# A change to a kernel

A Trainium2 kernel in raw Bass. Each change is traced through the code before it is run; then its result is given, and at the end why.

## The inputs

From the reference program:

~~~python
D_MODEL = 1024
BATCH = 1
SEQ = 256
DEPTH = 1
DEC_BATCH = 1
DEC_SEQ = 512
PAST_LEN = 128
D_REC = 512
N_REC_HEADS = 8
REC_HEAD = D_REC // N_REC_HEADS
CONV_W = 4
CONV_LEFT = 2
LRU_C = 8.0
D_SGU = 512
N_SGU_HEADS = 8
SGU_HEAD = D_SGU // N_SGU_HEADS
CHUNK = 128
D_MIX = D_REC + D_SGU
D_IN = 2 * D_REC + 2 * D_SGU
N_GROUPS = 4
N_EXP_PER_GROUP = 4
N_EXPERTS = N_GROUPS * N_EXP_PER_GROUP
TOP_K = 2
D_EXPERT = 512
D_PLE = 256
EPS = 1e-6
kernel_name = "hymba_style_rglru_sgu_hiermoe_encoder"
~~~

The reference program's inputs, by name, type and shape:

~~~text
x_prompt: float32 [1, 256, 1024]
x_sample: float32 [1, 512, 1024]
p_prompt: float32 [1, 1, 256, 256]
p_sample: float32 [1, 1, 512, 256]
g_mix: float32 [1, 1024]
w_in: float32 [1, 1024, 2048]
conv_w: float32 [1, 4, 512]
conv_b: float32 [1, 512]
lru_w_a: float32 [1, 2, 8, 64, 64]
lru_b_a: float32 [1, 2, 512]
lru_w_x: float32 [1, 2, 8, 64, 64]
lru_b_x: float32 [1, 2, 512]
lru_lambda: float32 [1, 2, 512]
sgu_ln_g: float32 [1, 512]
sgu_ln_b: float32 [1, 512]
sgu_w_s: float32 [1, 8, 128, 128]
sgu_b_s: float32 [1, 8, 128]
g_rec_out: float32 [1, 512]
g_sgu_out: float32 [1, 512]
w_out: float32 [1, 1024, 1024]
g_ffn: float32 [1, 1024]
w_router_group: float32 [1, 1024, 4]
b_router_group: float32 [1, 4]
w_router_expert: float32 [1, 1024, 16]
b_router_expert: float32 [1, 16]
w_exp_gate: float32 [1, 16, 1024, 512]
w_exp_up: float32 [1, 16, 1024, 512]
w_exp_down: float32 [1, 16, 512, 1024]
g_ple: float32 [1, 1024]
w_ple_gate: float32 [1, 1024, 1024]
w_ple_proj: float32 [1, 256, 1024]
g_final: float32 [1024]
~~~

## The kernel

This version passes the check below. Parts that the changes do not touch are left out, as marked.

~~~python
from contextlib import ExitStack
import concourse.bass as bass
from concourse import mybir
F32 = mybir.dt.float32
F32R = mybir.dt.float32r
BF16 = mybir.dt.bfloat16
I32 = mybir.dt.int32
ALU = mybir.AluOpType
ACT = mybir.ActivationFunctionType
AX = mybir.AxisListType
P = 128
D = 1024
KD = D // P
NPROMPT, NSAMPLE = 256, 512
NTOK = NPROMPT + NSAMPLE
# ... lines 16 to 22 left out
NE = NG * NEG
DE = 512
F4 = DE // P
# ... lines 26 to 32 left out
QROWS = P // 4
QG = CAP // QROWS
MAX_OVER = 2 * NTOK // CAP
# ... lines 36 to 41 left out
def hybrid_encoder_kernel(nc, x_prompt, x_sample, p_prompt, p_sample, g_mix, w_in, conv_w, conv_b, lru_w_a,
# ... lines 43 to 49 left out
    def token_rows(prompt, sample, i):
        src, at = (prompt, i) if i < 2 else (sample, i - 2)
        return src[at * P:(at + 1) * P, :]
    with ExitStack() as ctx:
        def sb(name, shape, dt=F32):
            return ctx.enter_context(nc.sbuf_tensor(name, shape, dt))
        def sem(name):
            return ctx.enter_context(nc.semaphore(name))
        big_at = [(nc.sbuf_usable_end - 4 * (6 * 4096 + 3 * NT * D + 5 * NTOK + C4 * NTOK + NH * P)) // 32 * 32]
        def region(name, shape):
            at = big_at[0]
            big_at[0] += 4 * shape[1] * (shape[2] if len(shape) > 2 else 1)
            return (nc.alloc_sbuf_tensor_at(name, shape, F32, offset=at),
                    nc.alloc_sbuf_tensor_at(name + "_r", shape, F32R, offset=at))
# ... lines 64 to 136 left out
        def tiny(n):
            at = taken[0]
            taken[0] += n
            assert taken[0] <= 288
            return small[:, at:at + n]
# ... lines 142 to 144 left out
        at = 0
        for b in range(2):
            moe["xq", b] = regT[:, b * QG * QUARTER:(b + 1) * QG * QUARTER].rearrange("p (a c) -> p a c", a=QG)
            moe["y", b] = regN[:, at:at + D]
            at += D
        for b in range(2):
            moe["y2", b] = regN[0:CAP2, at:at + D]
            at += D
        first_rows = regT[:, 2 * QG * QUARTER:2 * QG * QUARTER + D].rearrange("p (c b) -> p b c", b=KD)
        first_more_rows = moe["y2", 0].rearrange("p (c b) -> p b c", b=KD)
        for b in range(2):
            moe["xT", b] = (regT if b == 0 else regN)[:, at:at + KD * CAP].rearrange("p (k s) -> p k s", k=KD)
# ... lines 157 to 165 left out
        silu = regR[:, 0:QG * P].rearrange("p (a j) -> p a j", a=QG)
        at_hid = F4 * CAP
        hid_hi = regRR[:, at_hid:at_hid + F4 * P].rearrange("p (f s) -> p f s", f=F4)
        hid, hid_lo = (x[:, at_hid + F4 * P:at_hid + 2 * F4 * P].rearrange("p (f s) -> p f s", f=F4) for x in (regR, regRR))
        more_parts = regRR[:, at_hid + 2 * F4 * P:2 * at_hid + at_hid].rearrange("p (f u) -> p f u", f=F4)
        more_hi, more_lo = more_parts[:, :, 0:CAP2], more_parts[:, :, CAP2:2 * CAP2]
        more_hid = regR[:, at_hid + 2 * F4 * P:2 * at_hid + at_hid].rearrange("p (f u) -> p f u", f=F4)[:, :, CAP2:2 * CAP2]
        spare = at + KD * CAP
# ... lines 174 to 182 left out
        bank = [ctx.enter_context(nc.psum_tensor(f"bank{b}", [P, 512], F32)) for b in range(8)]
# ... lines 184 to 224 left out
        gu_full, fourth_full, fifth_full = sem("gu_full"), sem("fourth_full"), sem("fifth_full")
        silu_done, hid_raw, hid_turned, hid_high, hid_done = (sem(x) for x in ("silu_done", "hid_raw", "hid_turned", "hid_high", "hid_done"))
# ... lines 227 to 230 left out
        ylo_drained, yhi_drained = sem("ylo_drained"), sem("yhi_drained")
# ... lines 232 to 271 left out
        number = {name: n for n, (name, _) in enumerate(groups)}
# ... lines 273 to 278 left out
        for name, _ in groups:
# ... lines 280 to 303 left out
        def ps(name):
            return bank[early_bank[name] if name in early_bank else place_in[name] % 8]
# ... lines 306 to 332 left out
        nlam, lab, lexp, lden, ls, ls2, lpoly, sp = (tiny(8) for _ in range(8))
# ... lines 334 to 336 left out
        first = taken[0]
        def tiny(n):
            at = taken[0] - first
            taken[0] += n
            assert at + n <= 5 * NTOK - 2900
            return regR[:, 2900 + at:2900 + at + n]
# ... lines 343 to 345 left out
        gsh, gexp, gone, gcand = (tiny(NT * NG).rearrange("p (i n) -> p i n", i=NT) for _ in range(4))
        el2, one1, one2, ecand = (tiny(NT * NE).rearrange("p (n e) -> p n e", e=NEG) for _ in range(4))
        m1g, m2g, e_idx = tiny(NT * NG), tiny(NT * NG), tiny(NT * NG)
        m1, m2, xe, den = (tiny(NT) for _ in range(4))
        place = [tiny(NT) for _ in range(2)]
        work = [regR[:, j * 160:j * 160 + NT * NE] for j in range(10)]
        oh1, oh2, chose, prefix, rank, slotm, lt = (w.rearrange("p (i e) -> p i e", i=NT) for w in work[:7])
        pick = work[7].rearrange("p (i e) -> p i e", i=NT)
        picks = [work[j].rearrange("p (i e) -> p i e", i=NT) for j in (8, 9)]
        choseb = sb("choseb", [P, NT * NE], BF16)
        first_pick = tiny(NT)
        first_place = regR[:, 1664:1664 + NT * CAP // 2].bitcast(BF16).rearrange("p (i s) -> p i s", i=NT)
        nexp, over, incl, excl, base = (tiny(NE) for _ in range(5))
        oq = regR[:, 1600:1600 + 4 * NE].rearrange("p (q e) -> p q e", q=4)
        ojn = regR[:, 1700:1700 + MAX_OVER * NE].rearrange("p (j e) -> p j e", j=MAX_OVER)
        oj2 = regR[:, 1900:1900 + MAX_OVER * NE].rearrange("p (j e) -> p j e", j=MAX_OVER)
        jexp, jfirst, jcnt = (tiny(MAX_OVER) for _ in range(3))
        T_NUM, T_EXP, T_COUNT = 0, 1, 16
        def yg(n):
# ... lines 365 to 370 stand in the diff
        def split_high(act, unit, loads=16):
            lo, hi = SPLIT[unit]
            act.wait_ge(ring_in[lo], loads)
            for q in range(4):
                c = slice(q * QW, (q + 1) * QW)
                nc.scalar.activation(ringR[:, hi, c], ring[:, lo, c], ACT.Copy).then_inc(hi_ready[unit], 1)
        def split_low(eng, engine, unit):
            lo, hi = SPLIT[unit]
            for q in range(4):
                c = slice(q * QW, (q + 1) * QW)
                eng.wait_ge(hi_ready[unit], q + 1)
                engine.tensor_tensor(ringR[:, lo, c], ring[:, lo, c], ringR[:, hi, c].bitcast(F32), ALU.subtract).then_inc(lo_ready[unit], 1)
        def both_parts(unit):
            return tuple(ringR[:, s, :].rearrange("p (k n) -> p k n", k=KD) for s in reversed(SPLIT[unit]))
        before = {0: 2, 1: 1, 2: 1, 3: 1, 4: 1, 5: 0}
        block = ctx.enter_context(nc.Block())
        @block.sync
        def _(sp):
            def load_in(s, col):
                sp.dma_start(slot3(s), w_in[:, col:col + DR].rearrange("(k p) n -> p k n", p=P)).then_inc(ring_in[s], 16)
            for i in range(NT):
                if i == 2:
                    for half, landed in enumerate((first_half_in, ring_in[0])):
                        sp.dma_start(slot3(0)[:, 4 * half:4 * half + 4, :], w_in[4 * half * P:4 * (half + 1) * P, 0:DR].rearrange("(k p) n -> p k n", p=P)).then_inc(landed, 16)
                sp.dma_start(h[:, i, :], token_rows(x_prompt, x_sample, i)).then_inc(x_in[i], 16)
            for g, src in enumerate((lru_w_a, lru_w_x)):
                for d in range(2):
                    for half in range(2):
                        lo = (half if g == 0 else 1 - half) * HD
                        dst = wbd[lo:lo + HD, (d * 2 + g) * C4 * HD:(d * 2 + g + 1) * C4 * HD].rearrange("i (c j) -> i c j", c=C4)
                        sp.dma_start(dst, src[d].rearrange("(c s) i j -> s i c j", s=2)[half]).then_inc(wbd_in, 16)
# ... lines 402 to 424 left out
            for j in range(4):
                cols = slice(j * 256, (j + 1) * 256)
# ... lines 427 to 443 left out
            def load_weights(s, src, e, waits):
                for sm, value in waits:
                    sp.wait_ge(sm, value)
                w = src[bass.ds(e, 1), :, :].rearrange("a r n -> (a r) n")
                dst = ring[:, s, :].rearrange("p (k n) -> p k n", k=F4) if src is w_exp_down else slot3(s)
# ... lines 449 to 459 left out
            with sp.Fori(1, NE // 2) as i:
                for par in range(2):
                    done = 2 * i + par - 1
                    gu, down = [(gu_full, 2 * done), (fourth_full, done), (fifth_full, done)], [(yhi_full, done), (thi_full, done)]
                    load_expert(par, 2 * i + par, (gu, gu, down))
            sp.wait_ge(routed, 1)
            more = sp.value_load(table[0:1, T_NUM:T_NUM + 1], min_val=0, max_val=MAX_OVER)
            with sp.If(more > 0):
                with sp.Fori(0, more) as j:
                    e = sp.value_load(table[0:1, bass.ds(j + T_EXP, 1)], min_val=0, max_val=NE - 1)
                    gu, down = [(gu_full, 2 * (NE + j)), (fourth_full, NE + j), (fifth_full, NE + j)], [(yhi_full, NE + j), (thi_full, NE + j)]
                    load_expert(0, e, (gu, gu, down))
                sp.wait_ge(yhi_full, NE + more)
                sp.wait_ge(thi_full, NE + more)
                sp.sem_inc(last_over, 1)
            sp.wait_ge(gu_full, 2 * (NE - 1))
            sp.wait_ge(fourth_full, NE - 1)
            sp.wait_ge(fifth_full, NE - 1)
# ... lines 478 to 485 left out
            for done, value, cols in ((fin_norm, NT, slice(0, 512)), (half_norm, 1, slice(512, D))):
                sp.wait_ge(done, value)
# ... lines 488 to 490 left out
        def _(pool):
# ... lines 492 to 533 left out
            nc.gpsimd.tensor_tensor(ringR[:, 0, 0:QW], ring[:, 0, 0:QW], ringR[:, 1, 0:QW].bitcast(F32), ALU.subtract).then_inc(first_low, 1)
# ... lines 535 to 569 left out
            def gather(par, ids, count):
                for a in range(3):
                    gather_group(par, ids(a), a, P)
                with pool.If(count < FEW + 1):
                    gather_group(par, ids(3), 3, NO_ROWS)
                with pool.Else():
                    gather_group(par, ids(3), 3, P)
                with pool.If(count < P + 1):
                    gather_group(par, ids(4), 4, NO_ROWS)
                with pool.Else():
# ... lines 580 to 585 left out
            pool.sem_inc(gather_go, 1)
# ... lines 587 to 589 left out
            pool.sem_inc(gather_go, 1)
# ... lines 591 to 593 left out
            pool.sem_inc(gather_go, 1)
# ... lines 595 to 598 left out
            for r in range(3, NE + 1):
                count = count_of(r)
                pool.wait_ge(x_turned, QG * (r - 2))
                gather(r % 2, ids_of(r), count)
            pool.wait_ge(routed, 1)
            more = pool.value_load(table[0:1, T_NUM:T_NUM + 1], min_val=0, max_val=MAX_OVER)
            with pool.If(more > 0):
                with pool.Fori(0, more) as j:
                    count = count_of(NE + j)
                    pool.wait_ge(x_turned, QG * (NE + j))
                    pool.wait_ge(ids_ready, 4 * QG * (j + 2))
                    pool.sem_inc(gather_go, 1)
                    gather(0, lambda a: overi[:, a:a + 1], count)
            pool.wait_ge(yhi_full, NE + more)
            pool.wait_ge(thi_full, NE + more)
            pool.wait_ge(y_stored[0], 32 * (NE // 2 + more))
            pool.wait_ge(y_stored[1], 32 * (NE // 2))
            pool.wait_ge(slots_ready, 1)
            pool.sem_inc(gather_go, 1)
# ... lines 618 to 634 left out
        def _(pe):
            pe.wait_ge(ones_set, 1)
            pe.wait_ge(g_row_in, 16)
            for j in range(2):
                nc.tensor.matmul(bank[6 + j][:, :], ones_row, g_row[:, j * 512:(j + 1) * 512], start=True, stop=True).then_inc(g_spread, 1)
            pe.wait_ge(consts, 13)
            def transposes(name, parts):
                wait_bank(pe, name)
                at = 0
                for src, n in parts:
                    q = nc.tensor.transpose(ps(name)[:src.shape[1], at:at + n], src, ident[0:n, 0:n])
                    at += n
# ... lines 647 to 652 left out
            def product3(name, out, terms, needs=lambda term: ()):
                wait_bank(pe, name)
                for k, (a, b) in enumerate(terms):
                    for landed, value in needs(k):
                        pe.wait_ge(landed, value)
# ... lines 658 to 697 left out
            def gate_products(c):
                for step in range(4):
                    s, low, high = 1 - step % 2, step // 2, 1 - step // 2
# ... lines 701 to 704 left out
                    gate_quarter(c, low, s, 0, 0)
                    gate_quarter(c, high, s, 0, HD)
                    gate_quarter(c, low, s, 1, 0)
                    q = gate_quarter(c, high, s, 1, HD)
# ... lines 709 to 824 left out
            for out, part in ((bank[5][:, 4 * NE:4 * NE + 2], slice(0, P)), (bank[5][0:CAP2, 4 * NE + 2:4 * NE + 4], slice(P, CAP))):
# ... lines 826 to 832 left out
            def all_ids():
                pe.wait_ge(onehot_ready, 4)
                pairs = [(a, t) for a in range(2) for t in range(NT)]
                for out, part in ((bank[5][:, 0:2 * NE], slice(0, P)), (bank[5][0:CAP2, 2 * NE:4 * NE], slice(P, CAP))):
                    for n, (a, t) in enumerate(pairs):
                        q = nc.tensor.matmul(out, place_of[a][:, t, part], named[a][:, t, :, :].rearrange("p e u -> p (e u)"),
                                             start=(n == 0), stop=(n == len(pairs) - 1))
                q.then_inc(ids_full, 1)
            def over_ids(j):
                pe.wait_ge(onehot_ready, j + 5)
                for t in range(NT):
                    nc.tensor.matmul(bank[5][:, 0:2], onehot[:, t, 0:P], tokid4[:, t, :], start=(t == 0), stop=(t == NT - 1))
                for t in range(NT):
                    q = nc.tensor.matmul(bank[5][0:CAP2, 2:4], onehot[:, t, P:CAP], tokid4[:, t, :], start=(t == 0), stop=(t == NT - 1))
                q.then_inc(ids_full, 1)
            def first_turn(part):
                b = bank[(7, 4, 6)[part]]
                for a in range(4 if part < 2 else KD):
                    if part < 2:
                        k = 4 * part + a
                        q = nc.tensor.transpose(b[:, a * P:(a + 1) * P], first_rows[:, k, :], ident[:])
# ... lines 854 to 865 stand in the diff
                        q = nc.tensor.matmul(out[lo:lo + QROWS], moe["xT", par][:, k, a * QROWS:(a + 1) * QROWS],
                                             ring[:, sg:sg + 2, k * DE + f * P:k * DE + (f + 1) * P],
                                             start=(k == 0), stop=(k == KD - 1), tile_position=(0, lo))
                return q
            def down(out, par, j):
                for f in range(F4):
                    high, low = down_hi[f][j], down_low(par, f, j)
                    x_high, x_low = hid_hi[:, f, :], hid_lo[:, f, :]
                    nc.tensor.matmul(out[:, :], x_high, high, start=(f == 0), stop=False)
                    nc.tensor.matmul(out[:, :], x_high, low, start=False, stop=False)
                    q = nc.tensor.matmul(out[:, :], x_low, high, start=False, stop=(f == F4 - 1))
                return q
            def further_down(out, par, j):
                for f in range(F4):
                    q = nc.tensor.matmul(out[0:2 * CAP2, :], more_parts[:, f, :], down_hi[f][j], start=(f == 0), stop=(f == F4 - 1))
                    if f < F4 - 1:
                        for g in range(2 * f, min(2 * f + 2, F4)):
                            nc.tensor.matmul(out[0:CAP2, :], more_hi[:, g, :], down_low(par, g, j), start=False, stop=False)
                return q
            def one_round(r, par, loads, prev_hidden):
                count = pe.value_load(table[0:1, bass.ds(r + T_COUNT, 1)], min_val=0, max_val=NTOK)
                sg, su, sd = moe_slots(par)
                if prev_hidden is None:
                    pe.wait_ge(t_drained, 3)
                else:
                    pe.wait_ge(x_turned, QG * r)
                pe.wait_ge(ring_in[sg], loads[0])
# ... lines 893 to 923 stand in the diff
            wait_drained(pe, "pp40")
            embed(5, 1, w_pp_early)
            wait_drained(pe, "rank")
            pe.wait_ge(first_in, 16)
            for part, last_there in enumerate(("pp41", "pp50", "pp51")):
                if part == 2:
                    pe.wait_ge(first_more_in, 16)
                wait_drained(pe, last_there)
                first_turn(part)
            pe.wait_ge(counted, 1)
            pe.wait_ge(banks_cleared, 1)
            def main_round(i, par, first):
                r = 2 * i + par
                loads = [16 * (before[s] + 1 + i) for s in moe_slots(par)]
                one_round(r, par, loads, None if first else r - 1)
            def over_round(j):
                pe.wait_ge(x_turned, QG * (NE + 1 + j))
                one_round(NE + j, 0, [16 * (before[s] + 1 + NE // 2 + j) for s in moe_slots(0)], NE - 1 + j)
            main_round(0, 0, True)
            main_round(0, 1, False)
            with pe.Fori(1, NE // 2) as i:
                main_round(i, 0, False)
                main_round(i, 1, False)
            pe.wait_ge(routed, 1)
            more = pe.value_load(table[0:1, T_NUM:T_NUM + 1], min_val=0, max_val=MAX_OVER)
            with pe.If(more > 0):
                with pe.Fori(0, more) as j:
                    pe.wait_ge(ylo_drained, 2 * (NE + j))
                    pe.wait_ge(yhi_drained, 2 * (NE + j))
# ... lines 953 to 958 stand in the diff
                    embed(i, j, w_pp)
            pe.wait_ge(x_turned, QG * (NE + more))
            pe.wait_ge(ids_ready, 4 * QG * (1 + more))
            pe.wait_ge(ylo_drained, 2 * (NE + more))
            pe.wait_ge(yhi_drained, 2 * (NE + more))
            pe.wait_ge(y2_summed, NE + more)
            pe.wait_ge(gathered[1], 16 * QG * (NE // 2))
            for j in range(2):
                embed(2, j, w_pp)
            def turn_h(i):
                pe.wait_ge(moe_added, 2 * (i + 1))
                for j in range(2):
                    transposes(f"n3T{i}{j}", [(h[:, i, (4 * j + a) * P:(4 * j + a + 1) * P], P) for a in range(4)])
            def ple_gate(i, j):
                name, b = f"pg{i}{j}", i % 2
                product3(name, ps(name)[:, :], [([n3T_hi[:, b, k, :], n3T_lo[:, b, k, :]], [x[:, k, :] for x in both_parts(f"pg{j}")]) for k in range(KD)],
                         lambda k: ([(lo_ready[f"pg{j}"], k + 2)] if i == 0 and k % 2 == 0 else []) +
                                   ([drained(f"n3T{i}{k // 4}")] if j == 0 and k % 4 == 0 else []))
            def ple_gate_last(name, at, n):
                b = LAST % 2
                product3(name, ps(name)[:, 0:n], [([n3T_hi[:, b, k, :], n3T_lo[:, b, k, :]], [x[:, k, at - 512:at - 512 + n] for x in both_parts("pg1")])
# ... lines 980 to 990 left out
        def _(act):
            ch = Chain(act, act_seq)
            def sumsq(i, dst, ready, value, done=sumsq_done):
                act.wait_ge(ready, value)
                nc.scalar.activation(ntok[:, i, :], h[:, i, :], ACT.Square, accum_out=dst).then_inc(done, 1)
            def drain(name, out, func=ACT.Identity, view=None, **kw):
                wait_full(act, name)
                nc.scalar.activation(out, ps(name)[:, 0:out.free_size()] if view is None else view, func, **kw).then_inc(act_drained, 1)
            def high_nT(i):
                for j in range(2):
                    name = f"nT{i}{j}"
                    wait_full(act, name)
                    nc.scalar.activation(nT_hi[:, 4 * j:4 * j + 4, i, :], ps(name)[:, :].rearrange("p (k t) -> p k t", k=4),
                                         ACT.Copy).then_inc(nT_high, 1)
# ... lines 1005 to 1016 left out
            def first_split_high(q):
                c = slice(q * QW, (q + 1) * QW)
                act.wait_ge(first_half_in if q < 2 else ring_in[0], 16)
                nc.scalar.activation(ringR[:, 1, c], ring[:, 0, c], ACT.Copy).then_inc(hi_ready["xr"], 1)
# ... lines 1021 to 1053 left out
            for c in range(C4):
# ... lines 1055 to 1060 left out
                for s, (t0, n) in reversed(tuple(enumerate(SEGS))):
# ... lines 1062 to 1089 left out
            for c, s in ys_order:
# ... lines 1091 to 1093 left out
                nc.scalar.activation(ys_hi[:, c, t0:t0 + n], ps(name)[:, 0:n], ACT.Copy,
# ... lines 1095 to 1098 left out
            for c in range(C4):
                nc.scalar.activation(xc_hi[:, c, :], xc[:, c, :], ACT.Copy, scale=chan[:, G_REC + c:G_REC + c + 1]).then_inc(rec_high, 1)
# ... lines 1101 to 1118 left out
                    take_part(i - 2)
                if i >= 1:
                    store_normed(i - 1)
                if i == NT - 1:
                    take_part(NT - 2)
                sumsq(i, ssum[:, NT + i:NT + i + 1], dve_drained, drain_count[f"out{i}1r"])
            take_turned(NT - 1)
            take_inputs(0)
            take_part(NT - 1)
            store_normed(NT - 1)
            take_inputs(1)
            def turned(part, par, t_at, b=bank[4]):
                act.wait_ge(t_full, 3 * t_at + part + 1)
                if part < 2:
                    nc.scalar.activation(moe["xT", par][:, 4 * part:4 * part + 4, 0:P],
                                         b[:, :].rearrange("p (k s) -> p k s", k=4), ACT.Copy).then_inc(t_drained, 1)
# ... lines 1135 to 1167 stand in the diff
                    for j in range(2):
                        nc.scalar.activation(down_hi[f][j], down_part(par, f, j), ACT.Copy).then_inc(down_high_done, 1)
            def y_out(r, par, first, store_count):
                count = act.value_load(table[0:1, bass.ds(r + T_COUNT, 1)], min_val=0, max_val=NTOK)
                act.wait_ge(yhi_full, r + 1)
                if store_count is not None:
                    act.wait_ge(y_stored[par], store_count)
                nc.scalar.activation(moe["y", par][:, 512:D], bank[7][:, :], ACT.Copy).then_inc(yhi_drained, 1)
                act.wait_ge(yhi_drained, 2 * r + 1)
                act.wait_ge(ylo_drained, 2 * r + 1)
                act.sem_inc(store_go, 1)
                with act.If(count < FEW + 1):
                    act.dma_start(y_dram[bass.ds(r * CAP, FEW), :], moe["y", par][0:FEW, :]).then_inc(y_stored[par], 16)
                with act.Else():
                    act.dma_start(y_dram[bass.ds(r * CAP, P), :], moe["y", par]).then_inc(y_stored[par], 16)
                act.wait_ge(thi_full, r + 1)
                nc.scalar.activation(moe["y2", par][:, 512:D], bank[5][0:CAP2, :], ACT.Copy).then_inc(yhi_drained, 1)
                act.wait_ge(yhi_drained, 2 * r + 2)
                act.wait_ge(ylo_drained, 2 * r + 2)
                act.wait_ge(y2_summed, r + 1)
                act.sem_inc(store_go, 1)
                with act.If(count < P + 1):
                    act.dma_start(y_dram[bass.ds(r * CAP + P, NO_ROWS), :], moe["y2", par][0:NO_ROWS, :]).then_inc(y_stored[par], 16)
                with act.Else():
                    act.dma_start(y_dram[bass.ds(r * CAP + P, CAP2), :], moe["y2", par]).then_inc(y_stored[par], 16)
# ... lines 1193 to 1199 stand in the diff
            for part in range(3):
                turned(part, 0, 0, bank[(7, 4, 6)[part]])
            act.wait_ge(route_max, 1)
            nc.scalar.activation(gexp, gsh, ACT.Exp).then_inc(route_exp, 1)
            nc.scalar.activation(xe, m2, ACT.Exp).then_inc(route_exp, 1)
            act.wait_ge(slots_ready, 1)
            main_round(0, 0, True)
            main_round(0, 1, False)
            with act.Fori(1, NE // 2) as i:
                main_round(i, 0, False)
                main_round(i, 1, False)
            more = act.value_load(table[0:1, T_NUM:T_NUM + 1], min_val=0, max_val=MAX_OVER)
# ... lines 1212 to 1218 stand in the diff
            def split_gate_high(unit):
                lo, hi = SPLIT[unit]
                act.wait_ge(ring_in[lo], ple_loads)
                for k in range(KD):
                    c = slice(k * DR, (k + 1) * DR)
                    nc.scalar.activation(ringR[:, hi, c], ring[:, lo, c], ACT.Copy,
                                         scale=chan[:, G_PLE + k:G_PLE + k + 1]).then_inc(hi_ready[unit], 1)
            def high_n3T(i):
                for j in range(2):
                    name = f"n3T{i}{j}"
                    wait_full(act, name)
                    nc.scalar.activation(n3T_hi[:, i % 2, 4 * j:4 * j + 4, :], ps(name)[:, :].rearrange("p (k t) -> p k t", k=4),
                                         ACT.Copy).then_inc(n3T_high, 1)
            def ple_sumsq(t):
                sumsq(t, ssum[:, 2 * NT + t:2 * NT + t + 1], moe_added, 2 * (t + 1))
            act.wait_ge(thi_full, NE + more)
            ple_loads = 16 * (1 + NE // 2 + more + 1)
# ... lines 1236 to 1241 left out
            act.wait_ge(y_stored[0], 32 * (NE // 2 + more))
# ... lines 1243 to 1260 left out
            def last_gate(part):
                name, at, n = last_parts[part]
# ... lines 1263 to 1265 left out
                nc.scalar.activation(sig[:, at // 512, at % 512:at % 512 + n], ps(name)[:, 0:n], ACT.Sigmoid,
                                     scale=rstd[:, 3 * NT - 1:3 * NT]).then_inc(act_drained, 1)
            def last_sumsq(part):
                name, at, n = last_parts[part]
                act.wait_ge(h_ready, 2 * LAST + part + 1)
                nc.scalar.activation(yg_buf[0][:, at:at + n], h[:, LAST, at:at + n], ACT.Square, accum_out=part_sum[:, part:part + 1]).then_inc(part_sumsq, 1)
# ... lines 1272 to 1279 left out
            nc.scalar.activation(ntok[:, LAST, 512:D], ntok[:, LAST, 512:D], ACT.Copy, scale=frstd[:, LAST:NT]).then_inc(half_norm, 1)
        @block.vector
        def _(dve):
# ... lines 1283 to 1293 left out
            def low_nT(i):
                for j in range(2):
                    dve.wait_ge(nT_high, 2 * i + j + 1)
                    drain(f"nT{i}{j}", lambda b: V.tensor_tensor(nT_lo[:, 4 * j:4 * j + 4, i, :], b[:, :].rearrange("p (k t) -> p k t", k=4),
                                                                 nT_hi[:, 4 * j:4 * j + 4, i, :].bitcast(F32), ALU.subtract))
# ... lines 1299 to 1306 left out
            for j in range(2):
                dve.wait_ge(g_spread, j + 1)
                V.tensor_copy(gB[:, j * 512:(j + 1) * 512], bank[6 + j][:, :]).then_inc(g_copied, 1)
# ... lines 1310 to 1313 left out
            for q in range(1, 4):
                c = slice(q * QW, (q + 1) * QW)
                dve.wait_ge(hi_ready["xr"], q + 1)
                V.tensor_tensor(ringR[:, 0, c], ring[:, 0, c], ringR[:, 1, c].bitcast(F32), ALU.subtract).then_inc(lo_ready["xr"], 1)
            drain("par", lambda b: V.tensor_copy(chan[:, :], b[:, 0:NPAR]))
# ... lines 1319 to 1344 left out
            def v_normalised(i):
# ... lines 1346 to 1348 left out
                link(V.tensor_scalar(v, v, mv[:, 2 * i:2 * i + 1], lrstd[:, i:i + 1], ALU.subtract, ALU.mult))
# ... lines 1350 to 1358 left out
            for c in range(C4):
# ... lines 1360 to 1370 left out
                for d in range(2):
                    dve.wait_ge(rec_mult, 2 * c + d + 1)
                    link(V.tensor_tensor(TI[d], TI[d], TR[d], ALU.mult))
                    for t0, n in SEGS:
                        way = slice(t0, t0 + n) if d == 0 else slice(t0 + n - 1, t0 - 1 if t0 else None, -1)
# ... lines 1376 to 1393 left out
            for at, (c, s) in enumerate(ys_order):
                t0, n = ((0, 512), (512, 256))[s]
                dve.wait_ge(ys_high, at + 1)
                drain(f"ysT{c}{s}", lambda b: V.scalar_tensor_tensor(out=ys_lo[:, c, t0:t0 + n], in0=b[:, 0:n], scalar=chan[:, G_SGU + c:G_SGU + c + 1],
                                                                     in1=ys_hi[:, c, t0:t0 + n].bitcast(F32), op0=ALU.mult, op1=ALU.subtract))
# ... lines 1399 to 1402 left out
            for c in range(C4):
                dve.wait_ge(rec_high, c + 1)
                V.scalar_tensor_tensor(out=xc_lo[:, c, :], in0=xc[:, c, :], scalar=chan[:, G_REC + c:G_REC + c + 1],
                                       in1=xc_hi[:, c, :].bitcast(F32), op0=ALU.mult, op1=ALU.subtract).then_inc(rec_g, 1)
# ... lines 1407 to 1466 left out
            post(V.tensor_tensor(gsh, glog, gmax.unsqueeze(2).to_broadcast(groups4), ALU.subtract))
# ... lines 1468 to 1481 left out
            def places_of(x, a):
                return x[a * QROWS:(a + 1) * QROWS, 0] if a < 4 else x[0:QROWS, 1]
# ... lines 1484 to 1495 left out
            V.tensor_reduce(first_f[:, 0:1], bank[5][:, 4 * NE:4 * NE + 2], AX.X, ALU.add).then_inc(first_sum, 1)
            V.tensor_reduce(first_f[0:CAP2, 1:2], bank[5][0:CAP2, 4 * NE + 2:4 * NE + 4], AX.X, ALU.add).then_inc(first_sum, 1)
# ... lines 1498 to 1512 left out
            V.tensor_reduce(idsf[:, 0, 1:NE], bank[5][:, 2:2 * NE].rearrange("p (e u) -> p e u", u=2), AX.X, ALU.add).then_inc(ids_sum, 1)
            V.tensor_reduce(idsf[0:CAP2, 1, 1:NE], bank[5][0:CAP2, 2 * NE + 2:4 * NE].rearrange("p (e u) -> p e u", u=2),
                            AX.X, ALU.add).then_inc(ids_sum, 1)
            dve.wait_ge(ids_sum, 2)
            for a in range(QG):
                for q in range(4):
                    V.tensor_scalar(idsi[q * QROWS:(q + 1) * QROWS, a, 1:NE], places_of(idsf, a)[:, 1:NE], float(q), None, ALU.add).then_inc(ids_ready, 1)
# ... lines 1520 to 1524 left out
            V.tensor_tensor(m2, m2, m1, ALU.subtract).then_inc(route_max, 1)
# ... lines 1526 to 1530 left out
            def take_ids(j, gathered_before):
                dve.wait_ge(ids_full, j + 2)
                dve.wait_ge(gathered[0], gathered_before)
                V.tensor_reduce(overf[:, 0:1], bank[5][:, 0:2], AX.X, ALU.add).then_inc(ids_sum, 1)
                V.tensor_reduce(overf[0:CAP2, 1:2], bank[5][0:CAP2, 2:4], AX.X, ALU.add).then_inc(ids_sum, 1)
                dve.wait_ge(ids_sum, 2 * (j + 2))
                for a in range(QG):
                    places = overf[a * QROWS:(a + 1) * QROWS, 0:1] if a < 4 else overf[0:QROWS, 1:2]
                    for q in range(4):
                        V.tensor_scalar(overi[q * QROWS:(q + 1) * QROWS, a:a + 1], places, float(q), None, ALU.add).then_inc(ids_ready, 1)
            def turn_rows(par, landed):
                dve.wait_ge(gathered[par], landed)
                for a in range(QG):
                    V.transpose(moe["xT", par][:, :, a * QROWS:(a + 1) * QROWS],
                                moe["xq", par][:, a, :].rearrange("p (c b) -> p b c", b=KD)).then_inc(x_turned, 1)
            wait_drained(dve, "pT11")
            post(V.memset(bank[5][0:CAP2, 4 * NE:], 0.0))
            V.memset(bank[5][CAP2:2 * CAP2, 2 * NE:], 0.0).then_inc(banks_cleared, 1)
# ... lines 1549 to 1553 left out
            link(V.tensor_tensor(excl, incl, over, ALU.subtract))
# ... lines 1555 to 1563 left out
            link(V.tensor_tensor(jfirst, iotaj, jfirst, ALU.subtract))
            link(V.tensor_scalar(offs[:], jfirst, 1.0, float(CAP), ALU.add, ALU.mult))
            link(V.tensor_tensor(jcnt, jcnt, offs[:], ALU.subtract))
# ... lines 1567 to 1570 left out
            V.tensor_copy(table[:, T_COUNT + NE:T_COUNT + NROUND], jcnt).then_inc(routed, 1)
            dve.wait_ge(route_exp, 2)
            link(V.tensor_reduce(gsum, gexp, AX.X, ALU.add))
            link(V.tensor_scalar(den, xe, 1.0, None, ALU.add))
            link(V.tensor_tensor(den, den, gsum, ALU.mult))
            link(V.reciprocal(wt1, den))
            link(V.tensor_tensor(wt2, wt1, xe, ALU.mult))
            link(V.tensor_scalar(base, excl, float(CAP), float((NE - 1) * CAP), ALU.mult, ALU.add))
            link(V.tensor_scalar(lt, rank, float(CAP), None, ALU.is_lt))
            bE = lambda a: a.unsqueeze(1).to_broadcast([P, NT, NE])
            link(V.tensor_scalar(slotm, bE(iota16[:]), float(CAP), None, ALU.mult))
            link(V.tensor_tensor(slotm, slotm, bE(base), ALU.subtract))
            link(V.tensor_tensor(slotm, slotm, lt, ALU.mult))
            link(V.tensor_tensor(slotm, slotm, bE(base), ALU.add))
            link(V.tensor_tensor(slotm, slotm, rank, ALU.add))
            for a, oh in enumerate((oh1, oh2)):
                link(V.tensor_tensor(pick, oh, slotm, ALU.mult))
# ... lines 1588 to 1612 stand in the diff
                        dve.wait_ge(down_high_done, 8 * r + 2 * f + j + 1)
                        V.tensor_tensor(down_low(par, f, j), down_part(par, f, j), down_hi[f][j].bitcast(F32), ALU.subtract).then_inc(down_low_done, 1)
            def y_out(r, par, store_count):
                dve.wait_ge(ylo_full, r + 1)
                if store_count is not None:
                    dve.wait_ge(y_stored[par], store_count)
                V.tensor_copy(moe["y", par][:, 0:512], bank[6][:, :]).then_inc(ylo_drained, 1)
                dve.wait_ge(tlo_full, r + 1)
                low, high = moe["y2", par][:, 0:512], moe["y2", par][:, 512:D]
                V.tensor_copy(low, bank[4][0:CAP2, :]).then_inc(y2_part, 1)
                dve.wait_ge(y2_part, r + 1)
                V.tensor_tensor(low, bank[4][CAP2:2 * CAP2, :], low, ALU.add).then_inc(ylo_drained, 1)
                dve.wait_ge(yhi_drained, 2 * r + 2)
                V.tensor_tensor(high, bank[5][CAP2:2 * CAP2, :], high, ALU.add).then_inc(y2_summed, 1)
            dve.wait_ge(routed, 1)
# ... lines 1628 to 1637 stand in the diff
            with dve.Fori(1, NE // 2) as i:
                for par in range(2):
                    main_round(i, par)
            more = dve.value_load(table[0:1, T_NUM:T_NUM + 1], min_val=0, max_val=MAX_OVER)
            with dve.If(more > 0):
                with dve.Fori(0, more) as j:
                    e = dve.value_load(table[0:1, bass.ds(j + T_EXP, 1)], min_val=0, max_val=NE - 1)
                    dve.wait_ge(ids_full, j + 1)
                    V.tensor_scalar(iota_o, iota[:], offs[:, bass.ds(j, 1)], None, ALU.add).then_inc(ramp_ready, 1)
                    dve.wait_ge(ramp_ready, j + 1)
                    make_onehot(j, e, iota_o)
# ... lines 1649 to 1657 stand in the diff
                dve.wait_ge(gF_in, 16)
                V.scalar_tensor_tensor(out=ntok[:, i, :], in0=h[:, i, :], scalar=frstd[:, i:i + 1], in1=gF,
                                       op0=ALU.mult, op1=ALU.mult).then_inc(fin_norm, 1)
            def split_gate_low(unit):
                lo, hi = SPLIT[unit]
                for k in range(KD):
                    c = slice(k * DR, (k + 1) * DR)
                    dve.wait_ge(hi_ready[unit], k + 1)
                    V.scalar_tensor_tensor(out=ringR[:, lo, c], in0=ring[:, lo, c], scalar=chan[:, G_PLE + k:G_PLE + k + 1],
                                           in1=ringR[:, hi, c].bitcast(F32), op0=ALU.mult, op1=ALU.subtract).then_inc(lo_ready[unit], 1)
            def add_experts(t):
                for a, wt in enumerate((wt1, wt2)):
                    n = 2 * t + a
                    hs = h[:, t, :]
                    dve.wait_ge(yg_in[n % NYG], 16 * (n // NYG + 1))
                    V.scalar_tensor_tensor(out=hs, in0=yg(n), scalar=wt[:, t:t + 1], in1=hs,
                                           op0=ALU.mult, op1=ALU.add).then_inc(moe_added, 1)
                    dve.wait_ge(moe_added, n + 1)
            def low_n3T(i):
                for j in range(2):
                    dve.wait_ge(n3T_high, 2 * i + j + 1)
                    drain(f"n3T{i}{j}", lambda b: V.tensor_tensor(n3T_lo[:, i % 2, 4 * j:4 * j + 4, :], b[:, :].rearrange("p (k t) -> p k t", k=4),
                                                                  n3T_hi[:, i % 2, 4 * j:4 * j + 4, :].bitcast(F32), ALU.subtract))
# ... lines 1681 to 1700 left out
            for part, (name, at, n) in enumerate(last_parts):
                dve.wait_ge(act_drained, drain_count[name])
                here = slice(at % 512, at % 512 + n)
                V.tensor_tensor(pgm[:, at // 512, here], pp_sb[2 * LAST + at // 512][:, here], sig[:, at // 512, here], ALU.mult).then_inc(pgm_done, 1)
                dve.wait_ge(pgm_done, 2 * LAST + part + 1)
                hs = h[:, LAST, at:at + n]
                V.tensor_tensor(hs, hs, pgm[:, at // 512, here], ALU.add).then_inc(h_ready, 1)
                dve.wait_ge(h_ready, 2 * LAST + part + 1)
                V.tensor_tensor(ntok[:, LAST, at:at + n], hs, gF[:, at:at + n], ALU.mult).then_inc(part_scaled, 1)
# ... lines 1710 to 1741 left out
~~~

## The check

Each version is built for the chip and then run in the instruction-level simulator with its race detector on. The run must end, and the outputs must be finite and agree with the reference within bounds. A version can fail by a data race, a semaphore race, a deadlock, NaN or inf, wrong values, a read of memory that it has not written, or a refusal by the build. The simulator fills memory that was never written with NaN and refuses most reads of bytes that still belong to an earlier tile.

## Change 1, to the kernel above

~~~diff
--- before.py
+++ after.py
@@ -365,6 +365,16 @@
             return yg_buf[n % NYG]
         def added_at(step):
             return {-2: (0, 1), -1: ()}.get(step, (step + 2,) if step + 2 < NT else ())
+        UNITS = ((0, 2), (3, 1), (2, 1), (4, 1))
+        def groups_psum(a, n):
+            b = bank[max(a - 1, 0)]
+            at = 2 * P if a == 1 else 0
+            return b[:, at:at + 2 * P * n].rearrange("p (a g j) -> p a g j", a=n, g=2)
+        def hidden_of(u):
+            a, n = UNITS[u]
+            if a == 4:
+                return more_hid, more_hi, more_lo
+            return tuple(x[:, :, a * QROWS:(a + n) * QROWS] for x in (hid, hid_hi, hid_lo))
         def moe_slots(par):
             return (1, 2, 3) if par == 0 else (4, 5, 0)
         QW = 1024
@@ -854,12 +864,9 @@
                     else:
                         q = nc.tensor.transpose(b[:, a * CAP2:(a + 1) * CAP2], first_more_rows[:, a, :], ident[0:CAP2, 0:CAP2])
                 q.then_inc(t_full, 1)
-            def group_psum(par, a):
-                b = bank[4] if a == 4 else bank[2 * par + a // 2]
-                return b[:, (a % 2) * 2 * P:(a % 2 + 1) * 2 * P].rearrange("p (g j) -> p g j", g=2)
             def group(a, par):
                 sg = moe_slots(par)[0]
-                out = group_psum(par, a)
+                out = groups_psum(a, 1)[:, 0]
                 for k in range(KD):
                     for f in range(F4):
                         lo = QROWS * f
@@ -893,31 +900,30 @@
                 pe.wait_ge(ring_in[su], loads[1])
                 group(0, par)
                 group(1, par).then_inc(gu_full, 1)
-                group(2, par).then_inc(gu_full, 1)
                 with pe.If(count < FEW + 1):
                     pe.sem_inc(fourth_full, 1)
+                with pe.Else():
+                    group(3, par).then_inc(fourth_full, 1)
+                group(2, par).then_inc(gu_full, 1)
+                with pe.If(count < P + 1):
                     pe.sem_inc(fifth_full, 1)
                 with pe.Else():
-                    group(3, par).then_inc(fourth_full, 1)
-                    with pe.If(count < P + 1):
-                        pe.sem_inc(fifth_full, 1)
-                    with pe.Else():
-                        if prev_hidden is not None:
-                            pe.wait_ge(ylo_drained, 2 * r)
-                        group(4, par).then_inc(fifth_full, 1)
+                    if prev_hidden is not None:
+                        pe.wait_ge(hid_done, 4 * r)
+                    group(4, par).then_inc(fifth_full, 1)
                 pe.wait_ge(down_low_done, 8 * (r + 1))
                 if prev_hidden is not None:
                     pe.wait_ge(ylo_drained, 2 * r)
                     pe.wait_ge(yhi_drained, 2 * r)
                     pe.wait_ge(y2_summed, r)
-                pe.wait_ge(hid_done, 3 * r + 2)
+                pe.wait_ge(hid_done, 4 * r + 3)
                 down(bank[6], par, 0).then_inc(ylo_full, 1)
                 down(bank[7], par, 1).then_inc(yhi_full, 1)
                 with pe.If(count < P + 1):
                     pe.sem_inc(tlo_full, 1)
                     pe.sem_inc(thi_full, 1)
                 with pe.Else():
-                    pe.wait_ge(hid_done, 3 * r + 3)
+                    pe.wait_ge(hid_done, 4 * r + 4)
                     further_down(bank[4], par, 0).then_inc(tlo_full, 1)
                     further_down(bank[5], par, 1).then_inc(thi_full, 1)
             all_ids()
@@ -953,6 +959,7 @@
                     pe.wait_ge(y2_summed, NE + j)
                     over_ids(j)
                     over_round(j)
+            pe.wait_ge(hid_done, 4 * (NE + more))
             pe.wait_ge(ring_in[3], 16 * (1 + NE // 2 + more + 1))
             for i in range(2):
                 for j in range(2):
@@ -1135,33 +1142,25 @@
                 else:
                     nc.scalar.activation(moe["xT", par][:, :, P:CAP],
                                          b[:, 0:KD * CAP2].rearrange("p (k s) -> p k s", k=KD), ACT.Copy).then_inc(t_drained, 1)
-            def silu_pair(r, par, half, first):
-                act.wait_ge(gu_full, 2 * r + half + 1)
-                if half == 1:
-                    act.wait_ge(fourth_full, r + 1)
+            def silu_unit(r, u, first):
+                landed, value = ((gu_full, 2 * r + 1), (fourth_full, r + 1), (gu_full, 2 * r + 2), (fifth_full, r + 1))[u]
+                a, n = UNITS[u]
+                act.wait_ge(landed, value)
                 if not first:
-                    act.wait_ge(hid_turned, 3 * r - 2 + half)
-                nc.scalar.activation(silu[:, 2 * half:2 * half + 2, :],
-                                     bank[2 * par + half][:, :].rearrange("p (a g j) -> p a g j", a=2, g=2)[:, :, 0, :], ACT.Silu).then_inc(silu_done, 1)
-            def silu_more(r, first):
-                act.wait_ge(fifth_full, r + 1)
-                if not first:
-                    act.wait_ge(hid_turned, 3 * r)
-                nc.scalar.activation(silu[:, 4, :], bank[4][:, 0:P], ACT.Silu).then_inc(silu_done, 1)
-            def hid_high_pair(r, half):
-                tokens = slice(2 * half * QROWS, 2 * (half + 1) * QROWS)
-                act.wait_ge(hid_turned, 3 * r + half + 1)
-                nc.scalar.activation(hid_hi[:, :, tokens], hid[:, :, tokens], ACT.Copy).then_inc(hid_high, 1)
-            def hid_high_more(r):
-                act.wait_ge(hid_turned, 3 * r + 3)
-                nc.scalar.activation(more_hi, more_hid, ACT.Copy).then_inc(hid_high, 1)
-            def take_hidden(r, par, first):
-                for half in range(2):
-                    silu_pair(r, par, half, first)
-                    if half == 1:
-                        silu_more(r, first)
-                    hid_high_pair(r, half)
-                hid_high_more(r)
+                    act.wait_ge(hid_turned, 4 * r - 3 + u)
+                nc.scalar.activation(silu[:, a:a + n, :], groups_psum(a, n)[:, :, 0, :], ACT.Silu).then_inc(silu_done, 1)
+            def high_unit(r, u):
+                raw, high, _ = hidden_of(u)
+                act.wait_ge(hid_turned, 4 * r + u + 1)
+                nc.scalar.activation(high, raw, ACT.Copy).then_inc(hid_high, 1)
+            def take_hidden(r, first):
+                silu_unit(r, 0, first)
+                silu_unit(r, 1, first)
+                high_unit(r, 0)
+                high_unit(r, 1)
+                for u in (2, 3):
+                    silu_unit(r, u, first)
+                    high_unit(r, u)
             def down_high(par, loads):
                 act.wait_ge(ring_in[moe_slots(par)[2]], loads)
                 for f in range(F4):
@@ -1193,7 +1192,7 @@
             def main_round(i, par, first):
                 r = 2 * i + par
                 down_high(par, 16 * (before[moe_slots(par)[2]] + 1 + i))
-                take_hidden(r, par, first)
+                take_hidden(r, first)
                 y_out(r, par, first, None if isinstance(i, int) else 32 * i)
             for name in early_pp:
                 drain(name, pp_sb[2 * int(name[2]) + int(name[3])])
@@ -1212,7 +1211,7 @@
             with act.If(more > 0):
                 with act.Fori(0, more) as j:
                     down_high(0, 16 * (before[moe_slots(0)[2]] + 1 + NE // 2 + j))
-                    take_hidden(NE + j, 0, False)
+                    take_hidden(NE + j, False)
                     y_out(NE + j, 0, False, 32 * (NE // 2 + j))
             def take_embed(i, j):
                 drain(f"pp{i}{j}", pp_sb[2 * i + j])
@@ -1588,25 +1587,27 @@
                 link(V.tensor_reduce(slotf[:, a, :], pick, AX.X, ALU.add))
                 link(V.tensor_copy(slots[:, a, :], slotf[:, a, :]))
             dve.sem_inc(slots_ready, 1)
-            def hid_pair(r, par, half):
-                dve.wait_ge(silu_done, 3 * r + half + 1)
-                two = slice(2 * half, 2 * half + 2)
-                tokens = slice(2 * half * QROWS, 2 * (half + 1) * QROWS)
-                up = bank[2 * par + half][:, :].rearrange("p (a g j) -> p a g j", a=2, g=2)[:, :, 1, :]
-                V.tensor_tensor(silu[:, two, :], silu[:, two, :], up, ALU.mult).then_inc(hid_raw, 1)
-                dve.wait_ge(hid_raw, 3 * r + half + 1)
-                for a in (2 * half, 2 * half + 1):
-                    q = V.transpose(hid[:, :, a * QROWS:(a + 1) * QROWS], silu[:, a, :].rearrange("p (j c) -> p c j", c=F4))
+            def turn_unit(r, u):
+                a, n = UNITS[u]
+                dve.wait_ge(silu_done, 4 * r + u + 1)
+                V.tensor_tensor(silu[:, a:a + n, :], silu[:, a:a + n, :], groups_psum(a, n)[:, :, 1, :], ALU.mult).then_inc(hid_raw, 1)
+                dve.wait_ge(hid_raw, 4 * r + u + 1)
+                raw = hidden_of(u)[0]
+                for at in range(n):
+                    q = V.transpose(raw[:, :, at * QROWS:(at + 1) * QROWS], silu[:, a + at, :].rearrange("p (j c) -> p c j", c=F4))
                 q.then_inc(hid_turned, 1)
-                dve.wait_ge(hid_high, 3 * r + half + 1)
-                V.tensor_tensor(hid_lo[:, :, tokens], hid[:, :, tokens], hid_hi[:, :, tokens].bitcast(F32), ALU.subtract).then_inc(hid_done, 1)
-            def hid_more(r):
-                dve.wait_ge(silu_done, 3 * r + 3)
-                V.tensor_tensor(silu[:, 4, :], silu[:, 4, :], bank[4][:, P:2 * P], ALU.mult).then_inc(hid_raw, 1)
-                dve.wait_ge(hid_raw, 3 * r + 3)
-                V.transpose(more_hid, silu[:, 4, :].rearrange("p (j c) -> p c j", c=F4)).then_inc(hid_turned, 1)
-                dve.wait_ge(hid_high, 3 * r + 3)
-                V.tensor_tensor(more_lo, more_hid, more_hi.bitcast(F32), ALU.subtract).then_inc(hid_done, 1)
+            def low_unit(r, u):
+                raw, high, low = hidden_of(u)
+                dve.wait_ge(hid_high, 4 * r + u + 1)
+                V.tensor_tensor(low, raw, high.bitcast(F32), ALU.subtract).then_inc(hid_done, 1)
+            def make_hidden(r):
+                turn_unit(r, 0)
+                turn_unit(r, 1)
+                low_unit(r, 0)
+                low_unit(r, 1)
+                for u in (2, 3):
+                    turn_unit(r, u)
+                    low_unit(r, u)
             def split_down(r, par):
                 for f in range(F4):
                     for j in range(2):
@@ -1628,10 +1629,8 @@
             def main_round(i, par):
                 r = 2 * i + par
                 split_down(r, par)
-                hid_pair(r, par, 0)
+                make_hidden(r)
                 turn_rows(1 - par, 16 * QG * (i + 1))
-                hid_pair(r, par, 1)
-                hid_more(r)
                 y_out(r, par, None if isinstance(i, int) else 32 * i)
             main_round(0, 0)
             main_round(0, 1)
@@ -1649,9 +1648,7 @@
                     take_ids(j, 16 * QG * (NE // 2 + j))
                     split_down(NE + j, 0)
                     turn_rows(0, 16 * QG * (NE // 2 + 1 + j))
-                    hid_pair(NE + j, 0, 0)
-                    hid_pair(NE + j, 0, 1)
-                    hid_more(NE + j)
+                    make_hidden(NE + j)
                     y_out(NE + j, 0, 32 * (NE // 2 + j))
             def final_norm(i):
                 dve.wait_ge(fin_rstd, i + 1)
~~~

### Trace

1. Hunks in order.
- Helpers: `UNITS`, `groups_psum` (banks 0 to 3, both parities) and `hidden_of`.
- PE `group`: output moves from `bank[2 * par + a // 2]` or bank 4 to `groups_psum`.
- PE `one_round`: group 3 now precedes group 2, the two Ifs are unnested, and the `hid_done` thresholds use 4 per round.
- PE tail: one added wait on `hid_done`.
- ACT: `silu_unit`, `high_unit`, and a `take_hidden` without `par`.
- DVE: `turn_unit`, `low_unit`, `make_hidden`; `turn_rows` moves behind the whole hidden computation, and the overflow round calls `make_hidden`.

2. Addresses. `bank[max(a - 1, 0)]` gives group 0 bank 0 columns 0:256, group 1 bank 0 columns 256:512, group 2 bank 1, group 3 bank 2 and group 4 bank 3, the last three at columns 0:256. `groups_psum(a, 1)[:, 0]` is [P, 2, 128], and the moving slice `ring[:, sg:sg + 2, ...128]` gives 2 by 128 columns, 256 in all. The unit (0,2) view covers 512 columns, and its gate slice is [P, 2, 128], like `silu[:, 0:2, :]`. Single units give [P, 1, 128] on both sides. Each DVE multiply has one PSUM input and one SBUF input, and ACT writes SBUF, so the operands are legal.

3. Accumulation bits: does group 1's `start` damage group 0 in bank 0? The Trainium skill's PSUM page says a first matmul clears the bits of the whole bank in its quadrants and leaves the data. Group 0 has issued all k before group 1 starts, and TensorE matmuls complete in order, so no open sum is lost. Within a group the four f outputs use different quadrants `lo = QROWS * f`.

4. Bank reuse is the central question: banks no longer alternate by parity, so can PE round r+1 overwrite bank 0 while round r reads it? PE round r passes `pe.wait_ge(hid_done, 4 * r + 3)` before `down`. For r=0 that is 3, the increments of `low_unit` 0, 1 and 2. `low_unit(r,2)` needs `hid_high` 4r+3, which needs `hid_turned` 4r+3, which follows `hid_raw` 4r+3. All readers of banks 0, 2 and 1 are therefore complete. Middle round r=7 needs 31 and last main round r=15 needs 63, the third increment of each round. The value cannot be met early, because DVE adds exactly four per round in unit order.

5. Bank 3 is not covered by that threshold. At r=1 `group(4)` waits `hid_done` 4, at r=15 it waits 60, and at overflow r=16 it waits 64, each including unit 3 of the preceding round. The DVE multiply and the ACT Silu on bank 3 precede that increment. The removed wait on `ylo_drained` guarded bank 4, which group 4 no longer writes. `further_down` into banks 4 and 5 still stands behind `ylo_drained`, `yhi_drained` and `y2_summed`.

6. Round 0 now writes banks 2 and 3, formerly first written in round 1. Could an early consumer still read them? PE has passed `wait_drained` for "pp40", "rank", "pp41", "pp50" and "pp51", as well as `counted`, `banks_cleared` and `t_drained` 3. The exact early bank map is left out. The printed waits sit at the end of the early drains, and nothing printed reads bank 2 or 3 after them.

7. Skipped groups: with count at most FEW, ACT still reads bank 2, and with count at most P it reads bank 3, contents stale. Is anything there unwritten in round 0? Earlier products place outputs over `place_in[name] % 8`, which includes both banks; widths are left out. From round 1 on it is stale finite data or a previous group. A skipped group corresponds to rows past the round's `count`, and the down contraction is over features, so token rows do not mix. No printed line shows an unwritten read.

8. `silu` buffer reuse: `act.wait_ge(hid_turned, 4 * r - 3 + u)` at r=1 requires 1, 2, 3 and 4 for units 0 to 3, each being the transpose of the same unit in round 0. At r=15 they are 57 to 60. `silu[:, a:a+n]` ranges are disjoint between units. The product-to-transpose dependency on DVE is guarded by `hid_raw` 4r+u+1.

9. `hid` parts: unit 1 writes tokens 3*QROWS to 4*QROWS and unit 2 writes 2*QROWS to 3*QROWS, so the three ordinary units cover all four groups. `hid` and `hid_lo` alias, and the subtraction is in place only after ACT's `hid_high` for that unit. Can ACT overwrite `hid_hi` while PE reads it in the previous `down`? ACT `y_out` waits `yhi_full` and `thi_full` r+1 first. DVE waits `yhi_drained` 2r+2, which implies both, before its next transposes. The `more_*` parts follow the same waits, and `further_down` waits the fourth increment, 4r+4.

10. Interlocking of ACT and DVE: ACT issues silu0, silu1, high0, high1; DVE issues turn0, turn1, low0, low1. turn1 needs silu1, already ahead of high0. high0 needs turn0. low0 needs high0. Units 2 and 3 then alternate silu, turn, high, low. PE supplies gu 2r+1, fourth, gu 2r+2 and fifth in exactly that order, and group 4 waits only on the previous round. No cycle forms.

11. `turn_rows(1 - par)` is later. Does round 1 starve? Round 1 needs `x_turned` QG, produced in DVE round 0 after `make_hidden(0)`, whose PE groups wait for `t_drained` and the loaded weights, not for `x_turned`. Pool's gather for r=3 needs QG*1, also supplied there. In round r the write to `xT[1-par]` follows `silu_done` of unit 3 in round r-1, hence `fifth_full`, so PE has finished reading it. In overflow, `turn_rows(0)` remains before `make_hidden`, matching PE's wait for QG*(NE+1+j).

12. Weight release: the loader requires `gu_full` 2*done, `fourth_full` done and `fifth_full` done. The sequencer `sem_inc` for a skipped group does not mark earlier matmuls complete, which is the PSUM page's warning. `gu_full`'s second increment is attached to group 2, the latest ordinary group, and group 4's own matmul carries `fifth_full`. A later round's fourth increment cannot overtake this one, since `hid_done` 4r+3 already depends on it. A small count's `fifth_full` increment precedes round r+1, and a real group 4 is followed by the wait on 4r+4.

13. Tail: `pe.wait_ge(hid_done, 4 * (NE + more))` is 64 with no overflow and 68 with one, exactly the total that DVE posts. It orders the last bank 3 read before `embed(0, 0)`, and DVE reaches it without needing the embeds.

14. The riskiest new access is PE's write of bank 0 in the next round, now the same bank as the preceding one, closed by `pe.wait_ge(hid_done, 4 * r + 3)`; bank 3 is closed by `pe.wait_ge(hid_done, 4 * r)` and the tail wait. The residual doubt is the unprinted early bank map. The forecast is that the version passes.

Verdict before the run: it passes the check (chance of passing: 85 in 100).

### Result

The version passed the check. It also gave the right result on a Trainium2 chip.

## Why change 1 passed

A near version failed with a data race:

~~~text
PsumBankConflict: PSUM bank conflict (core 0): Activation READ(bank1) and the earlier PE WRITE(bank1) both use PSUM bank 1, partitions 0-31, and nothing orders them: the earlier instruction is PE instruction #1413 and engine Activation is only synchronized with PE instructions through #1388.
Prior Instruction I-2946 :  PE Matmult out=[dt.float32@bank1_set:[[512, 32], [1, 256]]] in=[dt.float32@ring_49_set+7168:[[24576, 128], [4096, 2], [1, 128]], dt.float32@regT_53_set+5120:[[6144, 128], [1, 32]]] start_tensor_calc=False stop_tensor_calc=False tile_size=(128, 32) tile_position=(0, 0) 
[cut]
~~~

From that version to this one (the hunks that bear on the fault; 8 others are left out):

~~~diff
--- before.py
+++ after.py
@@ -367,7 +367,8 @@
             return {-2: (0, 1), -1: ()}.get(step, (step + 2,) if step + 2 < NT else ())
         UNITS = ((0, 2), (3, 1), (2, 1), (4, 1))
-        def groups_psum(par, a, n):
-            b = bank[4] if a == 4 else bank[2 * par + a // 2]
-            return b[:, (a % 2) * 2 * P:(a % 2 + n) * 2 * P].rearrange("p (a g j) -> p a g j", a=n, g=2)
+        def groups_psum(a, n):
+            b = bank[max(a - 1, 0)]
+            at = 2 * P if a == 1 else 0
+            return b[:, at:at + 2 * P * n].rearrange("p (a g j) -> p a g j", a=n, g=2)
         def hidden_of(u):
             a, n = UNITS[u]
@@ -866,5 +867,5 @@
             def group(a, par):
                 sg = moe_slots(par)[0]
-                out = groups_psum(par, a, 1)[:, 0]
+                out = groups_psum(a, 1)[:, 0]
                 for k in range(KD):
                     for f in range(F4):
@@ -909,5 +910,5 @@
                 with pe.Else():
                     if prev_hidden is not None:
-                        pe.wait_ge(ylo_drained, 2 * r)
+                        pe.wait_ge(hid_done, 4 * r)
                     group(4, par).then_inc(fifth_full, 1)
                 pe.wait_ge(down_low_done, 8 * (r + 1))
@@ -1147,16 +1149,16 @@
                 if not first:
                     act.wait_ge(hid_turned, 4 * r - 3 + u)
-                nc.scalar.activation(silu[:, a:a + n, :], groups_psum(par, a, n)[:, :, 0, :], ACT.Silu).then_inc(silu_done, 1)
+                nc.scalar.activation(silu[:, a:a + n, :], groups_psum(a, n)[:, :, 0, :], ACT.Silu).then_inc(silu_done, 1)
             def high_unit(r, u):
                 raw, high, _ = hidden_of(u)
                 act.wait_ge(hid_turned, 4 * r + u + 1)
                 nc.scalar.activation(high, raw, ACT.Copy).then_inc(hid_high, 1)
-            def take_hidden(r, par, first):
-                silu_unit(r, par, 0, first)
-                silu_unit(r, par, 1, first)
+            def take_hidden(r, first):
+                silu_unit(r, 0, first)
+                silu_unit(r, 1, first)
                 high_unit(r, 0)
                 high_unit(r, 1)
                 for u in (2, 3):
-                    silu_unit(r, par, u, first)
+                    silu_unit(r, u, first)
                     high_unit(r, u)
             def down_high(par, loads):
~~~

The weak place is inside one round. PE now issues group 3 before group 2, and `silu_unit` for unit 1 reads group 3 as soon as `fourth_full` reaches r+1, while group 2 is still being written. `b = bank[max(a - 1, 0)]` puts group 3 in bank 2 and group 2 in bank 1, so the two accesses need no order.

The near version used `bank[2 * par + a // 2]`, which at par 0 puts both groups in bank 1. Its message shows that overlap. The PE output is 256 columns from column 0, partitions 0-31, which is group 2 at f=0. Ring offset 7168 is slot 1 (4096) plus 6 × 512, so k=6, the 25th matmul of the group. Counting back from #1413, #1388 is the last matmul issued before group 2. Disjoint columns did not help: the PSUM page makes bank and quadrant the unit of collision.

Groups 0 and 1 still share bank 0, but unit 0's reader waits for `gu_full` at 2r+1, which group 1 posts last. Dropping the parity split makes every round reuse the same banks. `pe.wait_ge(hid_done, 4 * r + 3)` protects banks 0, 1 and 2, and `pe.wait_ge(hid_done, 4 * r)` protects bank 3.

The trace in hindsight. Steps 2, 4 and 5 carry the pass: separate banks for groups 2, 3 and 4, then the `hid_done` thresholds across rounds. Their counts hold (31, 63, 4, 60, 64). Step 14 names next-round reuse of bank 0 as the riskiest access. No step tests unit 1's read against group 2's write in the same round, the pair that broke the near version, though step 2's addresses close it. Step 11 leans on `fifth_full`, which is a bare `sem_inc` when group 4 is skipped; ACT's earlier wait for `gu_full` covers group 2 there. Steps 6, 7 and 13 rested on left-out bank maps, widths and embed code. For the simulated inputs, the result settles their doubts about the early banks and stale reads.

To carry over. When a change reorders matmul groups or lets a reader start after fewer of them, check each newly early PSUM read against the matmuls that follow in the same round, by bank and quadrant rather than by column. Then recheck the reuse of each bank in the next round.
